# RWKV in-context rate and modified key: affine steps moved from the Vector engine to the Scalar engine

A Trainium2 kernel in raw Bass, reviewed for correctness before it was run.

## The reference

~~~python
import jax, jax.numpy as jnp
from jax import lax
import numpy as np
D_MODEL = 1024
BATCH = 1
SEQ = 512
DEPTH = 1
CHUNK = 64
RWKV_HEADS = 16
RWKV_HEAD_DIM = 64
RWKV_DIM = RWKV_HEADS * RWKV_HEAD_DIM
DECAY_LORA = 64
ICL_LORA = 64
GATE_LORA = 128
RWKV_COLS = 3 * RWKV_DIM + DECAY_LORA + ICL_LORA + GATE_LORA
RWKV_SPLITS = (RWKV_DIM, 2 * RWKV_DIM, 3 * RWKV_DIM, 3 * RWKV_DIM + DECAY_LORA, 3 * RWKV_DIM + DECAY_LORA + ICL_LORA)
GN_EPS = 64e-5
ATT_HQ = 16
ATT_HKV = 4
ATT_GROUP = ATT_HQ // ATT_HKV
ATT_DH = 64
WINDOW = 128
WINDOW_CHUNKS = WINDOW // CHUNK
Q_COLS = ATT_HQ * ATT_DH
KV_COLS = ATT_HKV * ATT_DH
QKV_COLS = Q_COLS + 2 * KV_COLS
N_BRANCH = 2
GATE_COLS = N_BRANCH * D_MODEL
IN_COLS = RWKV_COLS + QKV_COLS + GATE_COLS
D_FF = 2816
CONV_WIDTH = 3
RMS_EPS = 1e-6
NEG_INF = -1e30
kernel_name = 'hybrid_rwkv7_swa_sink_convffn'
def rmsnorm(x, g):
    xf = x.astype(jnp.float32)
    y = xf * lax.rsqrt(jnp.mean(xf * xf, axis=-1, keepdims=True) + RMS_EPS)
    return (y * g.astype(jnp.float32)).astype(x.dtype)
def token_shift(z):
    return jnp.pad(z[:, :-1], ((0, 0), (1, 0), (0, 0)))
def rwkv7_time_mix(z, mu, w0, w2, a0, a2, g2, k_k, k_a, r_k, lnx_w, lnx_b):
    B, T, _ = z.shape
    f32 = jnp.float32
    z = z + (token_shift(z) - z) * mu
    r, k, v, zw, za, zg = jnp.split(z, RWKV_SPLITS, axis=-1)
    w_log = -jax.nn.softplus(-(w0 + jnp.tanh(zw) @ w2).astype(f32)) - 0.5
    decay = jnp.exp(-jnp.exp(w_log))
    a = jax.nn.sigmoid((a0 + za @ a2).astype(f32))
    g = jax.nn.sigmoid(zg) @ g2
    def heads(t):
        return t.reshape(B, T, RWKV_HEADS, RWKV_HEAD_DIM)
    kf = k.astype(f32)
    kk = heads(kf * k_k.astype(f32))
    kk = kk / jnp.maximum(jnp.sqrt(jnp.sum(kk * kk, axis=-1, keepdims=True)), 1e-12)
    k_mod = kf * (1.0 + (a - 1.0) * k_a.astype(f32))
    rh, wh, kh, vh, ah = heads(r.astype(f32)), heads(decay), heads(k_mod), heads(v.astype(f32)), heads(a)
    def tm(t):
        return jnp.swapaxes(t, 0, 1)
    def step(S, inp):
        r_t, w_t, k_t, v_t, aa_t, bb_t = inp
        sa = jnp.einsum('bhvk,bhk->bhv', S, aa_t)
        S = S * w_t[:, :, None, :] + sa[..., None] * bb_t[:, :, None, :] + v_t[..., None] * k_t[:, :, None, :]
        y_t = jnp.einsum('bhvk,bhk->bhv', S, r_t)
        return S, y_t
    S0 = jnp.zeros((B, RWKV_HEADS, RWKV_HEAD_DIM, RWKV_HEAD_DIM), f32)
    _, y = lax.scan(step, S0, (tm(rh), tm(wh), tm(kh), tm(vh), tm(-kk), tm(kk * ah)))
    y = tm(y)
    mean = jnp.mean(y, axis=-1, keepdims=True)
    var = jnp.mean(jnp.square(y - mean), axis=-1, keepdims=True)
    y = (y - mean) * lax.rsqrt(var + GN_EPS)
    y = y.reshape(B, T, RWKV_DIM) * lnx_w.astype(f32) + lnx_b.astype(f32)
    bonus = jnp.sum(rh * kh * r_k.astype(f32), axis=-1, keepdims=True) * vh
    y = (y + bonus.reshape(B, T, RWKV_DIM)) * g.astype(f32)
    return y.astype(z.dtype)
def window_sink_attention(q, k, v, sink):
    B, T, _ = q.shape
    f32 = jnp.float32
    n_chunks = T // CHUNK
    qb = q.reshape(B, n_chunks, CHUNK, ATT_HKV, ATT_GROUP, ATT_DH).astype(f32)
    kb = k.reshape(B, n_chunks, CHUNK, ATT_HKV, ATT_DH).astype(f32)
    vb = v.reshape(B, n_chunks, CHUNK, ATT_HKV, ATT_DH).astype(f32)
    pad = ((0, 0), (WINDOW_CHUNKS - 1, 0), (0, 0), (0, 0), (0, 0))
    kp = jnp.pad(kb, pad)
    vp = jnp.pad(vb, pad)
    keys = jnp.concatenate([kp[:, i:i + n_chunks] for i in range(WINDOW_CHUNKS)], axis=2)
    vals = jnp.concatenate([vp[:, i:i + n_chunks] for i in range(WINDOW_CHUNKS)], axis=2)
    key_chunk = (jnp.arange(n_chunks)[:, None] - (WINDOW_CHUNKS - 1)
                 + jnp.repeat(jnp.arange(WINDOW_CHUNKS), CHUNK)[None, :])
    valid = key_chunk >= 0
    s = jnp.einsum('bcqhgd,bckhd->bchgqk', qb, keys) * (ATT_DH ** -0.5)
    s = jnp.where(valid[None, :, None, None, None, :], s, NEG_INF)
    sink_logit = jnp.broadcast_to(sink.astype(f32).reshape(ATT_HKV, ATT_GROUP)[None, None, :, :, None, None],
                                  s.shape[:-1] + (1,))
    p = jax.nn.softmax(jnp.concatenate([s, sink_logit], axis=-1), axis=-1)[..., :-1]
    o = jnp.einsum('bchgqk,bckhd->bcqhgd', p, vals)
    return o.reshape(B, T, Q_COLS).astype(q.dtype)
def conv_ffn(h, w_up, conv_w, conv_b, w_down):
    T = h.shape[1]
    u = h @ w_up
    up = jnp.pad(u, ((0, 0), (CONV_WIDTH - 1, 0), (0, 0)))
    c = conv_b + sum(conv_w[i] * up[:, i:i + T] for i in range(CONV_WIDTH))
    gate, val = jnp.split(c, 2, axis=-1)
    return (jax.nn.silu(gate) * val) @ w_down
def setup_inputs(seed: int = 0) -> dict:
    key = jax.random.key(seed)
    ks = jax.random.split(key, 32)
    f32 = jnp.float32
    L = DEPTH
    def nrm(k, shape, scale):
        return jax.random.normal(k, shape, f32) * scale
    return {
        'x': nrm(ks[0], (BATCH, SEQ, D_MODEL), 1.0),
        'norm1_g': 1.0 + nrm(ks[1], (L, D_MODEL), 0.05),
        'w_in': nrm(ks[2], (L, D_MODEL, IN_COLS), D_MODEL ** -0.5),
        'rwkv_mu': jax.random.uniform(ks[3], (L, RWKV_COLS), f32),
        'w0': jax.random.uniform(ks[4], (L, RWKV_DIM), f32, -6.0, 0.0),
        'w2': nrm(ks[5], (L, DECAY_LORA, RWKV_DIM), 0.1),
        'a0': nrm(ks[6], (L, RWKV_DIM), 0.5),
        'a2': nrm(ks[7], (L, ICL_LORA, RWKV_DIM), ICL_LORA ** -0.5),
        'g2': nrm(ks[8], (L, GATE_LORA, RWKV_DIM), GATE_LORA ** -0.5),
        'k_k': 0.85 + nrm(ks[9], (L, RWKV_DIM), 0.05),
        'k_a': 1.0 + nrm(ks[10], (L, RWKV_DIM), 0.05),
        'r_k': nrm(ks[11], (L, RWKV_HEADS, RWKV_HEAD_DIM), 0.1),
        'lnx_w': 1.0 + nrm(ks[12], (L, RWKV_DIM), 0.05),
        'lnx_b': nrm(ks[13], (L, RWKV_DIM), 0.02),
        'b_qkv': nrm(ks[14], (L, QKV_COLS), 0.02),
        'attn_sink': nrm(ks[15], (L, ATT_HQ), 1.0),
        'gate_b': nrm(ks[16], (L, GATE_COLS), 0.1),
        'w_proj_a': nrm(ks[17], (L, RWKV_DIM, D_MODEL), RWKV_DIM ** -0.5),
        'w_proj_b': nrm(ks[18], (L, Q_COLS, D_MODEL), Q_COLS ** -0.5),
        'w_out': nrm(ks[19], (L, D_MODEL, D_MODEL), D_MODEL ** -0.5),
        'norm2_g': 1.0 + nrm(ks[20], (L, D_MODEL), 0.05),
        'w_up': nrm(ks[21], (L, D_MODEL, 2 * D_FF), D_MODEL ** -0.5),
        'conv_w': nrm(ks[22], (L, CONV_WIDTH, 2 * D_FF), CONV_WIDTH ** -0.5),
        'conv_b': nrm(ks[23], (L, 2 * D_FF), 0.02),
        'w_down': nrm(ks[24], (L, D_FF, D_MODEL), D_FF ** -0.5),
        'normf_g': 1.0 + nrm(ks[25], (D_MODEL,), 0.05),
    }
def reference(x, norm1_g, w_in, rwkv_mu, w0, w2, a0, a2, g2, k_k, k_a, r_k, lnx_w, lnx_b,
              b_qkv, attn_sink, gate_b, w_proj_a, w_proj_b, w_out, norm2_g, w_up, conv_w,
              conv_b, w_down, normf_g):
    for l in range(DEPTH):
        h = rmsnorm(x, norm1_g[l])
        z = h @ w_in[l]
        z_rwkv, z_qkv, z_gate = jnp.split(z, (RWKV_COLS, RWKV_COLS + QKV_COLS), axis=-1)
        z_qkv = z_qkv + b_qkv[l]
        q, k, v = jnp.split(z_qkv, (Q_COLS, Q_COLS + KV_COLS), axis=-1)
        gates = jax.nn.sigmoid(z_gate + gate_b[l])
        g_a, g_b = jnp.split(gates, N_BRANCH, axis=-1)
        y_a = rwkv7_time_mix(z_rwkv, rwkv_mu[l], w0[l], w2[l], a0[l], a2[l], g2[l],
                             k_k[l], k_a[l], r_k[l], lnx_w[l], lnx_b[l]) @ w_proj_a[l]
        y_b = window_sink_attention(q, k, v, attn_sink[l]) @ w_proj_b[l]
        x = x + (g_a * y_a + g_b * y_b) @ w_out[l]
        x = x + conv_ffn(rmsnorm(x, norm2_g[l]), w_up[l], conv_w[l], conv_b[l], w_down[l])
    return rmsnorm(x, normf_g)
_drawn_inputs = setup_inputs
def setup_inputs(seed=0):
    import zlib
    import numpy as np
    out = dict(_drawn_inputs(seed))
    spreads = {}
    factors = {'w2': 4.484,
     'k_k': 4.216,
     'k_a': 3.26,
     'lnx_w': 3.757,
     'lnx_b': 8.0,
     'b_qkv': 4.393,
     'attn_sink': 8.0,
     'gate_b': 4.425,
     'conv_b': 4.033}
    for name, (base, spread) in spreads.items():
        noise = np.random.default_rng([zlib.crc32(name.encode()), seed]).standard_normal(out[name].shape)
        drawn = base * np.exp(spread * noise) if base else spread * noise
        out[name] = __import__('jax').numpy.asarray(drawn.astype(out[name].dtype))
    for name, factor in factors.items():
        out[name] = (out[name] * factor).astype(out[name].dtype)
    return out
~~~

## The kernel before

This version passed the check below.

Parts that the change does not touch are left out, as marked.

~~~python
from contextlib import ExitStack, contextmanager
import numpy as np
import concourse.bass as bass
from concourse import mybir
F32 = mybir.dt.float32
F32R = mybir.dt.float32r
F16 = mybir.dt.float16
U32 = mybir.dt.uint32
ALU = mybir.AluOpType
ACT = mybir.ActivationFunctionType
AX = mybir.AxisListType.X
P = 128
T = 512
D = 1024
KT = D // P
NT = T // P
C = 128
HD = 64
PAIRS = 8
DFF = 2816
FT = DFF // P
RW = 3328
QKV = 1536
AC = 64
LEVELS = 7
CHAINED = 14
HALF_EXP = float(-0.5 * np.exp(-0.5))
NEG = -1e30
RAW, HL = 4, 2
N_AUX, N_QKV, N_RKV, N_GATE, N_PROJ, N_OUT, N_UP = 0, 2, 14, 38, 54, 70, 78
N_DOWN = N_UP + 2 * FT
N_END = N_DOWN + 3 * KT
DOWN_K = (8, 8, FT - 16)
PARAMS, N_PAR = {}, 0
for _name, _n in (("g1", 8), ("gn2", 8), ("mu", 26), ("w0", 8), ("a0", 8), ("kk", 8), ("ka", 8),
                  ("rk", 8), ("lw", 8), ("lb", 8), ("bq", 12), ("bg", 16),
                  ("cw0", 2 * FT), ("cw1", 2 * FT), ("cw2", 2 * FT), ("cb", 2 * FT)):
    PARAMS[_name] = (N_PAR, _n)
    N_PAR += _n
PAR_ROWS = (126, 88, 88)
class Chain:
    def __init__(self, eng, sem):
        self.eng, self.sem, self.base, self.k = eng, sem, 0, 0
    def __call__(self, ins):
        self.k += 1
        ins.then_inc(self.sem, 1)
        self.eng.wait_ge(self.sem, self.base + self.k)
# ... lines 48 to 55 left out
def build(nc, x, norm1_g, w_in, rwkv_mu, w0, w2, a0, a2, g2, k_k, k_a, r_k, lnx_w, lnx_b,
          b_qkv, attn_sink, gate_b, w_proj_a, w_proj_b, w_out, norm2_g, w_up, conv_w,
          conv_b, w_down, normf_g, out):
    with ExitStack() as ctx:
        def sb(name, shape, dt=F32):
            return ctx.enter_context(nc.sbuf_tensor(name, shape, dt))
        def sem(name):
            return ctx.enter_context(nc.semaphore(name))
        ident = sb("ident", [P, P])
        ident16 = sb("ident16", [P, P], F16)
        nident16 = sb("nident16", [P, P], F16)
        headones = sb("headones", [P, P])
        headmean = sb("headmean", [P, P])
        ones = sb("ones", [P, P])
        level_mask = sb("level_mask", [P, LEVELS, P], F16)
        causal = sb("causal", [P, 2 * C])
        notstart = sb("notstart", [P, T])
        notfirst = sb("notfirst", [P, AC * 9])
        par = sb("par", [P, N_PAR])
        col = {name: par[:, o:o + n] for name, (o, n) in PARAMS.items()}
        omu = sb("omu", [P, 26])
        whalf = sb("whalf", [P, KT])
        ahalf = sb("ahalf", [P, KT])
        eps_col = sb("eps_col", [P, 2])
        sink = sb("sink", [P, 8])
        lora = sb("lora", [P, D])
        g2s = sb("g2s", [P, D])
        lora_w_in = sb("lora_w_in", [P, T])
        lora_a_in = sb("lora_a_in", [P, T])
        lora_g_in = sb("lora_g_in", [P, T])
        raw = sb("raw", [P, RAW, KT, P])
        whi = sb("whi", [P, HL, KT, P], F32R)
        wlo = sb("wlo", [P, HL, KT, P], F32R)
        stat = sb("stat", [P, 16])
        carrier = sb("carrier", [P, 8])
        spare = sb("spare", [P, 1])
        arena_bytes = (nc.sbuf_top - nc.sbuf_base - 64) // 32 * 32
        arena = sb("arena", [P, arena_bytes // 4])
        base = nc.lookup_mloc(arena).addr
        K = 1024
        def size(shape, dt):
            return (int(np.prod(shape[1:])) * (2 if dt == F16 else 4) + 31) // 32 * 32
        def at(off, name, shape, dt=F32):
            assert off + size(shape, dt) <= arena_bytes, name
            return nc.alloc_sbuf_tensor_at(name, shape, dt, offset=base + off)
        def taker(off, end):
            place = [off]
            def take(name, shape, dt=F32):
                t = at(place[0], name, shape, dt)
                place[0] += size(shape, dt)
                assert place[0] <= end, name
                return t
            return take
        XHL, ZR, QR, KVR = 0, 32 * K, 80 * K, 96 * K
        WR = KVR + 2 * 2 * (T + AC) * 4
# ... lines 111 to 148 left out
        kkn = take("kkn", [P, T])
        kmod = take("kmod", [P, T])
        t0 = take("t0", [P, T])
        t1 = take("t1", [P, T])
        t2 = take("t2", [P, T])
        btok = take("btok", [P, NT, P])
        ktok = take("ktok", [P, NT, P])
# ... lines 156 to 195 left out
        gates = nc.dram_tensor("gates_scratch", (16, P, T), F32, kind="Internal").ap()
        ps = [ctx.enter_context(nc.psum_tensor(f"ps{b}", [P, T], F32)) for b in range(8)]
# ... lines 198 to 224 left out
        vwin_in = sem("vwin_in")
        vtok_ps = sem("vtok_ps")
        vtok_ready = sem("vtok_ready")
        sc_ready = sem("sc_ready")
        exp_done = sem("exp_done")
        probs_ready = sem("probs_ready")
        pt_ps = sem("pt_ps")
        pt_ready = sem("pt_ready")
        o_ps = sem("o_ps")
        o_done = sem("o_done")
        lora_copied = sem("lora_copied")
        g2_copied = sem("g2_copied")
        pair_done = sem("pair_done")
        lora_ps = sem("lora_ps")
        sq_ready = sem("sq_ready")
        ss_ps = sem("ss_ps")
        norm_ready = sem("norm_ready")
        kex_ready = sem("kex_ready")
        kn_ps = sem("kn_ps")
        kqn_ready = sem("kqn_ready")
        tanh_ready = sem("tanh_ready")
        rel_ready = sem("rel_ready")
        exps_ready = sem("exps_ready")
        ops_ready = sem("ops_ready")
        hats_ready = sem("hats_ready")
        kmod_ready = sem("kmod_ready")
        removed_ready = sem("removed_ready")
        end_ready = sem("end_ready")
        rk_product = sem("rk_product")
        rk_ready = sem("rk_ready")
        g_ps = sem("g_ps")
        g_ready = sem("g_ready")
        tok_ps = sem("tok_ps")
        tok_ready = sem("tok_ready")
        vp_ready = sem("vp_ready")
        n1_ready = sem("n1_ready")
        n2_ready = sem("n2_ready")
        v_ps = sem("v_ps")
        v_ready = sem("v_ready")
        y_ps = sem("y_ps")
        y_start = sem("y_start")
        y_ready = [sem(f"y_ready{g}") for g in range(2)]
        x_ps = sem("x_ps")
# ... lines 268 to 326 left out
        def flat(ap):
            return ap.rearrange("p a b -> p (a b)")
        def low_half(t, lv):
            return t.rearrange("p (x b c) -> p x b c", b=2, c=1 << lv)[:, :, 0, :]
        def high_half(t, lv):
            return t.rearrange("p (x b c) -> p x b c", b=2, c=1 << lv)[:, :, 1, :]
        def load_values(n, b):
            return (n - b) * 8 + 32
# ... lines 335 to 409 left out
        def _(pool):
# ... lines 411 to 418 left out
            pool.memset(eps_col[:, 0:1], 1e-6).then_inc(consts, 1)
            for name, src in (("ka", k_a[0]), ("rk", r_k[0].rearrange("h d -> (h d)")),
                              ("lw", lnx_w[0]), ("lb", lnx_b[0])):
                o, n = PARAMS[name]
# ... lines 423 to 433 left out
            chain(pool.memset(lora_a_in[0:HD, :], 0.0))
            chain(pool.memset(kb[:, :, 0:AC], 0.0))
            chain(pool.memset(vb[:, :, 0:AC], 0.0))
            chain(pool.memset(kc[0:HD, :, 1, :], 0.0))
            chain(pool.memset(vtok[:, :, 1:3, :], 0.0))
            pool.memset(kc[HD:P, :, 0, :], 0.0).then_inc(consts, 1)
            pool.dma_start(lora[0:HD, :], w2[0]).then_inc(misc_in, 16)
            pool.dma_start(lora[HD:P, :], a2[0]).then_inc(misc_in, 16)
            pool.dma_start(g2s[:, :], g2[0]).then_inc(misc_in, 16)
            sv = attn_sink[0].rearrange("(half g ii b) -> b g ii half", half=2, g=2, ii=2)
            for b in range(2):
                for u in range(4):
                    g, ii = divmod(u, 2)
                    src = sv[b][g][ii:ii + 1].to_broadcast([HD, 2])
                    pool.dma_start(sink[b * HD:(b + 1) * HD, 2 * u:2 * u + 2], src,
                                   allow_slow_non_contiguous=True).then_inc(misc_in, 16)
            pool.wait_ge(consts, 2)
            diagonal(ident16, 1.0)
            diagonal(nident16, -1.0)
            chain(pool.memset(eps_col[:, 1:2], 64e-5))
            chain(pool.memset(ones[:, :], 1.0))
            for t, value in ((headones, 1.0), (headmean, 1.0 / HD)):
                chain(pool.memset(t[:, :], 0.0))
                for h in range(2):
                    chain(pool.memset(t[h * HD:(h + 1) * HD, h * HD:(h + 1) * HD], value))
            chain(pool.memset(causal[:, :], 1.0))
            for o, op in ((0, ALU.is_gt), (C, ALU.is_ge)):
                chain(pool.affine_select(out=causal[:, o:o + C], in_=causal[:, o:o + C],
                                         compare_op=op, fill=0.0, base=0, pattern=[[1, C]],
                                         channel_multiplier=-1))
            chain(pool.memset(level_mask[:, :, :], 0.0))
            for lv in range(LEVELS):
                m = 1 << lv
                view = level_mask[:, lv, :].rearrange("p (a b c) -> p a b c", b=2, c=m)[:, :, 0, :]
                chain(pool.memset(view, 1.0))
                n = P // (2 * m)
                chain(pool.affine_select(out=view, in_=view, compare_op=ALU.is_ge, fill=0.0,
                                         base=-m, pattern=[[-2 * m, n], [0, m]],
                                         channel_multiplier=1))
                chain(pool.affine_select(out=view, in_=view, compare_op=ALU.is_ge, fill=0.0,
                                         base=2 * m - 1, pattern=[[2 * m, n], [0, m]],
                                         channel_multiplier=-1))
            chain(pool.memset(notstart[:, :], 1.0))
# ... lines 477 to 494 left out
            def remainder(p):
                pool.wait_ge(n1_ready, p + 1)
                pool.tensor_tensor(n2[:, :, :, :], gb[:, :, :, 0:C], n1[:, :, :, :], ALU.subtract)\
                    .then_inc(n2_ready, 1)
            def to_chunk_end(n):
                k_p = z[:, bass.ds(n + 8, 1), :].rearrange("p a t -> p (a t)")
                pool.wait_ge(kmod_ready, n + 1)
                pool.tensor_tensor(k_p, z[:, bass.ds(n, 1), :].rearrange("p a t -> p (a t)"),
                                   kmod[:, :], ALU.mult).then_inc(rk_product, 1)
                pool.wait_ge(exps_ready, n + 1)
                pool.tensor_tensor(t0[:, :].rearrange("p (j t) -> p j t", t=C),
# ... lines 506 to 509 left out
                pool.wait_ge(removed_ready, n + 1)
                pool.tensor_tensor(t2[:, :], t1[:, :], t0[:, :], ALU.mult)
                pool.tensor_tensor(t0[:, :], kmod[:, :], t0[:, :], ALU.mult)\
                    .then_inc(hats_ready, 1)
            pool.wait_ge(misc_in, 16 * 11)
# ... lines 515 to 566 left out
        def _(act):
# ... lines 568 to 586 left out
            act.activation(stat[:, 4:8], stat[:, 0:4], ACT.Sqrt, scale=1.0 / D,
                           bias=eps_col[:, 0:1]).then_inc(x_sq, 1)
            act.wait_ge(par_t, 1)
            act.activation(par[:, :], ps[7][:, 0:N_PAR], ACT.Copy).then_inc(par_ready, 1)
# ... lines 591 to 593 left out
            for k in range(KT):
                act.wait_ge(x_t, k + 1)
                act.activation(xh[:, k, :], ps[2 + k % 4][:, :], ACT.Copy,
                               scale=col["g1"][:, k:k + 1]).then_inc(xh_ready, 1)
            def keep(dst, n, bank, mt):
                act.wait_ge(slot_done, n + 1)
# ... lines 600 to 610 left out
            act.activation(lora_g_in[:, :], mixed[:, 1, :], ACT.Sigmoid)
            def biased(dst, n, bank, func, bias):
                act.wait_ge(slot_done, n + 1)
                act.activation(dst, ps[bank][:, :], func, bias=bias).then_inc(ps_free, 1)
            oq = PARAMS["bq"][0]
            act.wait_ge(ps_free, N_QKV)
# ... lines 617 to 641 left out
            def exponentials(c):
                act.wait_ge(sc_ready, c + 1)
                for u in range(8):
                    act.activation(sc[:, u, :], sc[:, u, :], ACT.Exp, bias=nmx[:, u:u + 1],
                                   accum_out=den[:, u:u + 1])
                act.activation(es[:, :], es[:, :], ACT.Exp).then_inc(exp_done, 1)
# ... lines 648 to 665 left out
            act.wait_ge(ps_free, N_GATE)
            def pcol(name, n):
                return par[:, bass.ds(n + PARAMS[name][0], 1)]
            def key_square(n):
                act.activation(t2[:, :], z[:, bass.ds(n + 8, 1), :], ACT.Square,
                               scale=pcol("kk", n)).then_inc(sq_ready, 1)
                act.activation(vfix[:, :], z[:, bass.ds(n + 16, 1), :], ACT.Copy)
            def attend(i, c, w, follow=2):
                def gate_tile(u):
                    n = i * 4 + N_GATE + 2 * w + u
                    act.wait_ge(gst_free[u], c + 1)
                    biased(gst[:, u, :], n, u, ACT.Identity,
                           par[:, bass.ds(i * 4 + og + 2 * w + u, 1)])
                if follow == 0:
# ... lines 680 to 698 left out
                if follow == 0:
                    return
                gate_tile(1)
            og = PARAMS["bg"][0]
            with act.Fori(0, 3) as i:
                for w in range(2):
                    attend(i, i * 2 + w, w)
            attend(3, 6, 0, follow=1)
            attend(3, 7, 1, follow=0)
            def key_norm(n):
                act.wait_ge(ss_ps, n + 1)
                act.activation(knorm[:, :], ps[6][:, 0:2 * NT], ACT.Sqrt).then_inc(norm_ready, 1)
            def key_norm_back(n):
                act.wait_ge(kn_ps, n + 1)
                act.activation(kqn[:, :], ps[6][:, :], ACT.Copy).then_inc(kqn_ready, 1)
            def decay_tanh(n):
                act.wait_ge(lora_ps, n * 2 + 1)
                act.activation(t0[:, :], ps[5][:, :], ACT.Tanh, scale=0.5,
                               bias=whalf[:, bass.ds(n, 1)]).then_inc(tanh_ready, 1)
            def rate_tanh(n):
                act.wait_ge(lora_ps, n * 2 + 2)
                act.activation(t1[:, :], ps[7][:, :], ACT.Tanh, scale=0.5,
                               bias=ahalf[:, bass.ds(n, 1)]).then_inc(tanh_ready, 1)
            def exponentials_of(n, par2):
                act.wait_ge(rel_ready, n + 1)
                cum = wcum[:, :].rearrange("p (j t) -> p j t", t=C)
                act.activation(e[:, :, 1:C + 1], t0[:, :].rearrange("p (j t) -> p j t", t=C), ACT.Exp)
                act.activation(e[:, :, 0:1], cum[:, :, C // 2 - 1:C // 2], ACT.Exp, scale=-1.0)
                act.activation(em[:, par2, :].unsqueeze(2), cum[:, :, C // 2 - 1:C // 2], ACT.Exp)
                act.activation(dtot[:, par2, :].unsqueeze(2), cum[:, :, C - 1:C], ACT.Exp)
                act.activation(ei[:, :], t0[:, :], ACT.Exp, scale=-1.0).then_inc(exps_ready, 1)
                table(ACT.Sqrt)
            def norm_head(d):
                act.wait_ge(out_ps, d + 1)
                act.activation(ysb[:, :], ps[6][:, :], ACT.Copy).then_inc(y_copied, 1)
            def norm_square(d):
                act.wait_ge(yc_ready, d + 1)
                act.activation(ysq[:, :], ysb[:, :], ACT.Square).then_inc(ysq_ready, 1)
            def deviation(d):
                act.wait_ge(var_ps, d + 1)
                act.activation(ystd[:, :], ps[4][:, 0:2 * NT], ACT.Sqrt, bias=eps_col[:, 1:2])\
                    .then_inc(std_ready, 1)
            def copies(n, d):
                if d is not None:
                    norm_head(d)
                act.wait_ge(g_ready, n * 8 + 4)
                act.activation(n1[:, :, :, :], gb[:, :, :, 0:C], ACT.Copy).then_inc(n1_ready, 1)
                if d is not None:
                    norm_square(d)
                act.wait_ge(tok_ps, n + 1)
                act.activation(flat(btok), ps[0][:, :], ACT.Copy).then_inc(tok_ready, 1)
                act.activation(flat(ktok), ps[1][:, :], ACT.Copy).then_inc(tok_ready, 1)
            def group(t, g):
                return t[:, 2 * g:2 * g + 2].rearrange("p j h t -> p (j h t)")
            def invert(n, par2, d, following=True):
                def transposed(lv):
# ... lines 755 to 760 left out
                for lv in range(LEVELS):
                    if lv:
                        transposed(lv - 1)
                        act.wait_ge(y_ps, n * (2 * LEVELS - 2) + (2 * lv - 1))
                        act.activation(low_half(group(yy, 0), lv), low_half(ps[0][:, :], lv),
                                       ACT.Copy).then_inc(y_ready[0], 1)
                    if lv == 0 and d is not None:
                        deviation(d)
                    if lv == 3 and following:
                        key_norm(n + 1)
                        table(ACT.Tanh)
                    if lv == 2:
                        act.wait_ge(rk_product, n + 1)
                        act.activation(z[:, bass.ds(n + 8, 1), :], z[:, bass.ds(n + 8, 1), :],
                                       ACT.Copy, scale=pcol("rk", n)).then_inc(rk_ready, 1)
                    if lv == 5 and following:
                        decay_tanh(n + 1)
# ... lines 778 to 797 left out
            exponentials_of(0, 0)
            copies(0, None)
            key_square(1)
            invert(0, 0, None)
            with act.Fori(0, 3) as i:
                step(i * 2 + 1, 1)
# ... lines 804 to 844 left out
            act.wait_ge(tot_ps, 1)
            act.activation(stat[:, 0:NT], ps[2][:, 0:NT], ACT.Sqrt, scale=1.0 / D,
                           bias=eps_col[:, 0:1]).then_inc(rms_ready, 1)
            for k in range(KT):
                act.wait_ge(xs_ready, k + 1)
                act.activation(xnh[:, k, :], sq1[:, k % 2, :], ACT.Copy,
                               scale=col["gn2"][:, k:k + 1]).then_inc(xnh_ready, 1)
            with act.Fori(0, FT // 2) as i:
                for u in range(4):
# ... lines 854 to 856 left out
                    c, half = (cg, cv)[u % 2], (u % 2) * FT
                    act.activation(c[:, :], ps[u % 2][:, :], ACT.Identity,
                                   scale=par[:, bass.ds(j + (PARAMS["cw2"][0] + half), 1)],
                                   bias=par[:, bass.ds(j + (PARAMS["cb"][0] + half), 1)])\
                        .then_inc(half_read, 1)
                    if u % 2 == 0:
# ... lines 863 to 883 left out
            act.wait_ge(ysum_ready, 1)
            act.activation(stat[:, 4:8], stat[:, 0:4], ACT.Sqrt, scale=1.0 / D,
                           bias=eps_col[:, 0:1]).then_inc(y_rms, 1)
            act.wait_ge(ysum_ready, 2)
            act.wait_ge(y_gained, KT)
            for j in (1, 3):
                act.activation(yt[:, j, :], yt[:, j, :], ACT.Copy, scale=stat[:, 8 + j:9 + j])\
                    .then_inc(out_ready[1], 1)
        @block.vector
        def _(dve):
            chain = Chain(dve, dve_chain)
            def split(n, b, hb):
                dve.wait_ge(w_hi, n + 1)
                dve.tensor_tensor(flat(wlo[:, hb]), flat(raw[:, b]), flat(whi[:, hb]).bitcast(F32),
                                  ALU.subtract).then_inc(w_lo, 1)
            def lo_part(dst, src, hi, s, k):
                dve.tensor_tensor(dst, src, hi.bitcast(F32), ALU.subtract).then_inc(s, k)
            dve.wait_ge(x_sq, 1)
            chain(dve.reciprocal(stat[:, 8:12], stat[:, 4:8]))
            for j in range(NT):
                dve.tensor_scalar(xt[:, j, :], xt[:, j, :], stat[:, 8 + j:9 + j], None, ALU.mult)\
                    .then_inc(x_scaled, 1)
            dve.wait_ge(par_ready, 1)
            dve.tensor_scalar(whalf[:, :], col["w0"], 0.5, None, ALU.mult)
            dve.tensor_scalar(ahalf[:, :], col["a0"], 0.5, None, ALU.mult)
            dve.tensor_scalar(omu[:, :], col["mu"], -1.0, 1.0, ALU.mult, ALU.add)\
                .then_inc(par_ready, 1)
            split(0, 0, 0)
            split(1, 1, 1)
            for k in range(KT):
                dve.wait_ge(xh_ready, k + 1)
                dve.scalar_tensor_tensor(xl[:, k, :], ps[2 + k % 4][:, :], col["g1"][:, k:k + 1],
                                         xh[:, k, :].bitcast(F32), ALU.mult, ALU.subtract)\
                    .then_inc(xl_ready, 1)
            om = PARAMS["mu"][0]
            def shift(dst, n, bank, mt):
                dve.wait_ge(half_read, n + 1 if isinstance(n, int) and n < 2 else n - (N_RKV - 2) + 1)
                dve.scalar_tensor_tensor(dst[:, 1:T], ps[bank][:, 0:T - 1],
                                         par[:, bass.ds(mt + om, 1)], dst[:, 1:T], ALU.mult,
                                         ALU.add).then_inc(ps_free, 1)
            split(2, 2, 0)
            shift(mixed[:, 0, :], 0, 0, 24)
            split(3, 3, 1)
            shift(mixed[:, 1, :], 1, 1, 25)
            with dve.Fori(0, 3) as i:
                for u in range(4):
                    split(i * 4 + N_QKV + u + 2, u % RAW, u % 2)
            def maxima(c):
                mask = notfirst[:, bass.ds(c * AC, P)].unsqueeze(1).to_broadcast([P, 4, P])
                dve.wait_ge(scores_ps, c + 1)
                for g in range(2):
                    last = dve.tensor_tensor(sc[:, 4 * g:4 * g + 4, :],
                                             ps[2 + g][:, :].rearrange("p (u k) -> p u k", k=P),
                                             mask, ALU.add)
                chain(last)
                chain(dve.tensor_reduce(mx[:, :], sc[:, :, :], AX, ALU.max))
                chain(dve.tensor_tensor(mx[:, :], mx[:, :], sink[:, :], ALU.max))
                dve.tensor_scalar(nmx[:, :], mx[:, :], -1.0, None, ALU.mult)
                dve.tensor_tensor(es[:, :], sink[:, :], mx[:, :], ALU.subtract)\
                    .then_inc(sc_ready, 1)
            def normalise(c):
                dve.wait_ge(exp_done, c + 1)
                chain(dve.tensor_tensor(den[:, :], den[:, :], es[:, :], ALU.add))
                chain(dve.reciprocal(den[:, :], den[:, :]))
                dve.tensor_tensor(sc[:, :, :], sc[:, :, :],
# ... lines 949 to 981 left out
            attend(3, 7, 1, last=True)
            def pcol(name, n):
                return par[:, bass.ds(n + PARAMS[name][0], 1)]
            def tile(n):
                return z[:, bass.ds(n, 1), :].rearrange("p a t -> p (a t)")
            def chunks(t):
                return t.rearrange("p (j t) -> p j t", t=C)
            def decays(n):
                dve.wait_ge(tanh_ready, n * 2 + 1)
                chain(dve.tensor_scalar(t0[:, :], t0[:, :], 1.0, HALF_EXP, ALU.add, ALU.mult))
                chain(dve.tensor_tensor_scan(wcum[:, :], notstart[:, :], t0[:, :], 0.0,
                                             ALU.mult, ALU.add))
                dve.tensor_tensor(chunks(t0[:, :]), chunks(wcum[:, :]),
                                  chunks(wcum[:, :])[:, :, C // 2 - 1:C // 2].to_broadcast(
                                      [P, NT, C]), ALU.subtract).then_inc(rel_ready, 1)
            def prepare(n, par2):
                r_p, k_p = tile(n), tile(n + 8)
                def key():
                    dve.wait_ge(kqn_ready, n + 1)
                    dve.scalar_tensor_tensor(kkn[:, :], k_p, pcol("kk", n), kqn[:, :], ALU.mult,
                                             ALU.mult)
                def rates():
                    dve.wait_ge(tanh_ready, n * 2 + 2)
                    chain(dve.tensor_scalar(t1[:, :], t1[:, :], 0.5, 0.5, ALU.mult, ALU.add))
                def factor():
                    chain(dve.tensor_scalar(t2[:, :], t1[:, :], 1.0, pcol("ka", n), ALU.subtract,
                                            ALU.mult))
                def modified():
                    dve.scalar_tensor_tensor(kmod[:, :], t2[:, :], 1.0, k_p, ALU.add, ALU.mult)\
                        .then_inc(kmod_ready, 1)
                def removed():
                    chain(dve.tensor_tensor(t1[:, :], kkn[:, :], t1[:, :], ALU.mult))
                def a_tilde():
                    dve.wait_ge(exps_ready, n + 1)
                    if isinstance(n, int) and n == 0:
                        dve.wait_ge(consts, 3)
                        for u in range(2):
                            dve.wait_ge(gst_free[u], 9)
                    dve.scalar_tensor_tensor(ar[:, par2, :, 0:C], chunks(kkn[:, :]), -1.0,
                                             e[:, :, 0:C], ALU.mult, ALU.mult)\
                        .then_inc(removed_ready, 1)
                def r_tilde():
                    dve.tensor_tensor(ar[:, par2, :, C:2 * C], chunks(r_p), e[:, :, 1:C + 1],
                                      ALU.mult)
                def padded(dst, src, h, last=False):
                    def piece():
                        hs = slice(h * HD, (h + 1) * HD)
                        ins = dve.tensor_tensor(dst[hs, h, :], src[hs, :], ei[hs, :], ALU.mult)
                        if last:
                            ins.then_inc(ops_ready, 1)
                    return piece
                return [key, rates, factor, modified, removed, a_tilde, r_tilde,
                        padded(bp, t1, 0), padded(bp, t1, 1), padded(kp, kmod, 0),
                        padded(kp, kmod, 1, last=True)]
            def value_tokens(n):
                dve.wait_ge(tok_ps, n + 1)
                dve.tensor_copy(vp[:, :, 0:4:3, :],
                                ps[2][:, :].rearrange("p (j h v) -> p j h v", h=2, v=HD))\
                    .then_inc(vp_ready, 1)
            def spread(dst, src):
                return dve.tensor_copy(dst[:, :].rearrange("p (u v) -> p u v", v=HD),
                                       src[:, :].unsqueeze(2).to_broadcast([P, 2 * NT, HD]))
            def key_norms(n):
                dve.wait_ge(norm_ready, n + 1)
                chain(dve.tensor_scalar(knorm[:, :], knorm[:, :], 1e-12, None, ALU.max))
                chain(dve.reciprocal(knorm[:, :], knorm[:, :]))
                spread(kqn, knorm).then_inc(kex_ready, 1)
            def deviations(d):
                dve.wait_ge(std_ready, d + 1)
                chain(dve.reciprocal(ystd[:, :], ystd[:, :]))
                spread(ysq, ystd).then_inc(vex_ready, 1)
            def masked(n, f):
                dst = (gb, gk)[f // 4][:, f % 4]
# ... lines 1055 to 1060 left out
            def centre(d):
                dve.wait_ge(mean_ps, d + 1)
                dve.tensor_tensor(ysb[:, :], ysb[:, :], ps[4][:, :], ALU.subtract)\
                    .then_inc(yc_ready, 1)
            def add_bonus(d):
                dve.wait_ge(bonus_ps, d + 1)
                chain(dve.tensor_tensor(tile(d + 8), tile(d + 16), ps[5][:, :], ALU.mult))
            def scaled_output(d):
                dve.wait_ge(rstd_ps, d + 1)
                chain(dve.scalar_tensor_tensor(ysb[:, :], ysb[:, :], pcol("lw", d), ps[4][:, :],
                                               ALU.mult, ALU.mult))
            def with_bonus(d):
                chain(dve.scalar_tensor_tensor(ysb[:, :], ysb[:, :], pcol("lb", d), tile(d + 8),
                                               ALU.add, ALU.add))
            def gated(d):
                dve.wait_ge(gmul_ps, d + 1)
                dve.tensor_tensor(tile(d), ysb[:, :], ps[7][:, :], ALU.mult).then_inc(pair_done, 1)
            def invert(n, d, following=True):
                for lv in range(LEVELS):
# ... lines 1080 to 1095 left out
                    if lv == 0:
                        for g in range(2):
# ... lines 1098 to 1100 left out
                            dve.tensor_tensor(yg, vg, ident16[:, :].unsqueeze(1).to_broadcast(
                                [P, 4, C]), ALU.add).then_inc(y_start, 1)
                    else:
                        yg = low_half(yy[:, 2:4].rearrange("p j h t -> p (j h t)"), lv)
                        dve.wait_ge(y_ps, n * (2 * LEVELS - 2) + 2 * lv)
                        dve.tensor_tensor(yg, low_half(ps[2][:, :], lv), yg, ALU.add)\
                            .then_inc(y_ready[1], 1)
                    if lv == 1 and d is not None:
                        deviations(d)
                    if lv == 4 and following:
                        key_norms(n + 1)
                    if lv >= 2 and lv < 6 and d is not None:
                        (add_bonus, scaled_output, with_bonus, gated)[lv - 2](d)
                if following:
                    decays(n + 1)
                for g in range(2):
                    dve.wait_ge(n_ps, n * 2 + g + 1)
                    dve.tensor_tensor(xf[:, 2 * g:2 * g + 2].rearrange("p j h t -> p (j h t)"),
                                      ps[2 * g][:, :],
                                      xx[:, 2 * g:2 * g + 2].rearrange("p j h t -> p (j h t)"),
                                      ALU.add).then_inc(xf_ready, 1)
            def scan(d, par2, pieces):
                pieces = list(pieces)
# ... lines 1124 to 1187 left out
            with dve.Fori(0, 4) as i:
                for u in range(4):
# ... lines 1190 to 1196 left out
                    else:
# ... lines 1198 to 1200 left out
                        dve.tensor_tensor(ta[:, u // 2, :], ta[:, u // 2, :], gs[:, u // 2, 1, :],
                                          ALU.add).then_inc(mix_ready, 1)
                        dve.wait_ge(mh_ready, m + 1)
                        lo_part(ml[:, bass.ds(m, 1), :], ta[:, u // 2, :].unsqueeze(1),
# ... lines 1205 to 1235 left out
            with chain.loop(FT // 2, 4) as i:
                for u in range(4):
# ... lines 1238 to 1245 left out
                    dve.scalar_tensor_tensor(
                        c[:, 2:T], ps[u % 2][:, 0:T - 2],
                        par[:, bass.ds(j + (PARAMS["cw0"][0] + half), 1)], c[:, 2:T],
                        ALU.mult, ALU.add).then_inc(ps_free, 1)
                    if u % 2:
                        dve.wait_ge(ps_free, n + 1)
# ... lines 1252 to 1255 left out
                        dve.tensor_tensor(hl[:, bass.ds(j, 1), :], cv[:, :],
                                          hh[:, bass.ds(j, 1), :].bitcast(F32),
                                          ALU.subtract).then_inc(hl_ready, 1)
            dve.wait_ge(gf_in, 16)
            def gained(t, b):
# ... lines 1261 to 1283 left out
            dve.wait_ge(y_sq, KT)
            dve.tensor_reduce(stat[:, 0:4], ysums[:, :, :], AX, ALU.add).then_inc(ysum_ready, 1)
            dve.wait_ge(y_rms, 1)
            dve.reciprocal(stat[:, 8:12], stat[:, 4:8]).then_inc(ysum_ready, 1)
# ... lines 1288 to 1293 left out
        def _(pe):
            def product(n, hb, bank, hi, lo, kn=KT, first=True, last=True, tile_n=None,
                        before_last=None, ready=None):
                pe.wait_ge(w_lo, n + 1)
# ... lines 1298 to 1328 left out
            for n in range(2):
                product(n, n % 2, n % 2, xs(xh), xs(xl),
                        ready=(lambda k: pe.wait_ge(xl_ready, k + 1)) if n == 0 else None)
            def tiles(i, n0):
                for u in range(4):
# ... lines 1334 to 1404 left out
            def key_sums(n):
                pe.wait_ge(sq_ready, n + 1)
                by_token(6, t2, headones).then_inc(ss_ps, 1)
            def key_norms(n):
                pe.wait_ge(kex_ready, n + 1)
# ... lines 1410 to 1598 left out
            with pe.Fori(0, 2) as i:
                for u in range(4):
# ... lines 1601 to 1606 left out
                    product(n, u % 2, u % 2, xs(mh), xs(ml), tile_n=n, before_last=residual,
                            ready=(lambda k: pe.wait_ge(ml_ready, k + 1)) if u == 0 else None)
            pe.wait_ge(acc_ready, 9)
            for j in range(NT):
# ... lines 1611 to 1618 left out
            with pe.Fori(0, FT // 2) as i:
                for u in range(4):
                    n = i * 4 + N_UP + u
                    product(n, u % 2, u % 2, xs(xnh), xs(xnl), tile_n=n,
                            ready=(lambda k: pe.wait_ge(xnl_ready, k + 1)) if u == 0 else None)
            def turn_output(t, b):
                pe.wait_ge(ps_free, t + (N_DOWN + 1))
# ... lines 1626 to 1641 left out
_INS = ["x", "norm1_g", "w_in", "rwkv_mu", "w0", "w2", "a0", "a2", "g2", "k_k", "k_a", "r_k",
        "lnx_w", "lnx_b", "b_qkv", "attn_sink", "gate_b", "w_proj_a", "w_proj_b", "w_out",
        "norm2_g", "w_up", "conv_w", "conv_b", "w_down", "normf_g"]
def kernel(**inputs):
# ... lines 1646 to 1649 left out
    for name in _INS:
        a = np.ascontiguousarray(inputs[name])
        arrays[f"in_{name}"] = a
        args.append(nc.dram_tensor(f"in_{name}", a.shape, mybir.dt.from_np(a.dtype),
                                   kind="ExternalInput").ap())
    args.append(nc.dram_tensor("out", (1, T, D), F32, kind="ExternalOutput").ap())
# ... lines 1656 to 1658 left out
~~~

## The change

The change takes two full-width elementwise passes per head pair off the Vector engine. After the rate tanh, the Scalar engine now produces the rate, `0.5*tanh + 0.5`, and the key factor `1 + (a-1)*k_a`. It writes the factor as `tanh*kahalf + kabase`, using per-channel columns prepared once at the start. The Vector engine then needs one multiply to form `kmod`, its piece list loses `rates` and `factor`, and `CHAINED` drops by two to match.

~~~diff
--- before.py
+++ after.py
@@ -22,9 +22,9 @@
 RW = 3328
 QKV = 1536
 AC = 64
 LEVELS = 7
-CHAINED = 14
+CHAINED = 12
 HALF_EXP = float(-0.5 * np.exp(-0.5))
 NEG = -1e30
 RAW, HL = 4, 2
 N_AUX, N_QKV, N_RKV, N_GATE, N_PROJ, N_OUT, N_UP = 0, 2, 14, 38, 54, 70, 78
@@ -75,9 +75,12 @@
         col = {name: par[:, o:o + n] for name, (o, n) in PARAMS.items()}
         omu = sb("omu", [P, 26])
         whalf = sb("whalf", [P, KT])
         ahalf = sb("ahalf", [P, KT])
+        kahalf = sb("kahalf", [P, KT])
+        kabase = sb("kabase", [P, KT])
         eps_col = sb("eps_col", [P, 2])
+        half_col = sb("half_col", [P, 1])
         sink = sb("sink", [P, 8])
         lora = sb("lora", [P, D])
         g2s = sb("g2s", [P, D])
         lora_w_in = sb("lora_w_in", [P, T])
@@ -242,8 +245,9 @@
         kex_ready = sem("kex_ready")
         kn_ps = sem("kn_ps")
         kqn_ready = sem("kqn_ready")
         tanh_ready = sem("tanh_ready")
+        rate_ready = sem("rate_ready")
         rel_ready = sem("rel_ready")
         exps_ready = sem("exps_ready")
         ops_ready = sem("ops_ready")
         hats_ready = sem("hats_ready")
@@ -451,8 +455,9 @@
             diagonal(ident16, 1.0)
             diagonal(nident16, -1.0)
             chain(pool.memset(eps_col[:, 1:2], 64e-5))
             chain(pool.memset(ones[:, :], 1.0))
+            chain(pool.memset(half_col[:, :], 0.5))
             for t, value in ((headones, 1.0), (headmean, 1.0 / HD)):
                 chain(pool.memset(t[:, :], 0.0))
                 for h in range(2):
                     chain(pool.memset(t[h * HD:(h + 1) * HD, h * HD:(h + 1) * HD], value))
@@ -717,9 +722,14 @@
                                bias=whalf[:, bass.ds(n, 1)]).then_inc(tanh_ready, 1)
             def rate_tanh(n):
                 act.wait_ge(lora_ps, n * 2 + 2)
                 act.activation(t1[:, :], ps[7][:, :], ACT.Tanh, scale=0.5,
-                               bias=ahalf[:, bass.ds(n, 1)]).then_inc(tanh_ready, 1)
+                               bias=ahalf[:, bass.ds(n, 1)]).then_inc(rate_ready, 1)
+                act.wait_ge(rate_ready, n + 1)
+                act.activation(t2[:, :], t1[:, :], ACT.Identity, scale=kahalf[:, bass.ds(n, 1)],
+                               bias=kabase[:, bass.ds(n, 1)])
+                act.activation(t1[:, :], t1[:, :], ACT.Identity, scale=0.5,
+                               bias=half_col[:, 0:1]).then_inc(tanh_ready, 1)
             def exponentials_of(n, par2):
                 act.wait_ge(rel_ready, n + 1)
                 cum = wcum[:, :].rearrange("p (j t) -> p j t", t=C)
                 act.activation(e[:, :, 1:C + 1], t0[:, :].rearrange("p (j t) -> p j t", t=C), ACT.Exp)
@@ -905,8 +915,10 @@
                     .then_inc(x_scaled, 1)
             dve.wait_ge(par_ready, 1)
             dve.tensor_scalar(whalf[:, :], col["w0"], 0.5, None, ALU.mult)
             dve.tensor_scalar(ahalf[:, :], col["a0"], 0.5, None, ALU.mult)
+            dve.tensor_scalar(kahalf[:, :], col["ka"], 0.5, None, ALU.mult)
+            dve.tensor_scalar(kabase[:, :], col["ka"], -0.5, 1.0, ALU.mult, ALU.add)
             dve.tensor_scalar(omu[:, :], col["mu"], -1.0, 1.0, ALU.mult, ALU.add)\
                 .then_inc(par_ready, 1)
             split(0, 0, 0)
             split(1, 1, 1)
@@ -999,17 +1011,11 @@
                 def key():
                     dve.wait_ge(kqn_ready, n + 1)
                     dve.scalar_tensor_tensor(kkn[:, :], k_p, pcol("kk", n), kqn[:, :], ALU.mult,
                                              ALU.mult)
-                def rates():
+                def modified():
                     dve.wait_ge(tanh_ready, n * 2 + 2)
-                    chain(dve.tensor_scalar(t1[:, :], t1[:, :], 0.5, 0.5, ALU.mult, ALU.add))
-                def factor():
-                    chain(dve.tensor_scalar(t2[:, :], t1[:, :], 1.0, pcol("ka", n), ALU.subtract,
-                                            ALU.mult))
-                def modified():
-                    dve.scalar_tensor_tensor(kmod[:, :], t2[:, :], 1.0, k_p, ALU.add, ALU.mult)\
-                        .then_inc(kmod_ready, 1)
+                    dve.tensor_tensor(kmod[:, :], t2[:, :], k_p, ALU.mult).then_inc(kmod_ready, 1)
                 def removed():
                     chain(dve.tensor_tensor(t1[:, :], kkn[:, :], t1[:, :], ALU.mult))
                 def a_tilde():
                     dve.wait_ge(exps_ready, n + 1)
@@ -1029,9 +1035,9 @@
                         ins = dve.tensor_tensor(dst[hs, h, :], src[hs, :], ei[hs, :], ALU.mult)
                         if last:
                             ins.then_inc(ops_ready, 1)
                     return piece
-                return [key, rates, factor, modified, removed, a_tilde, r_tilde,
+                return [key, modified, removed, a_tilde, r_tilde,
                         padded(bp, t1, 0), padded(bp, t1, 1), padded(kp, kmod, 0),
                         padded(kp, kmod, 1, last=True)]
             def value_tokens(n):
                 dve.wait_ge(tok_ps, n + 1)
~~~

## The check

The check is the build for the chip, then a run in the instruction-level simulator with its race detector on. The run must end, and the outputs must be finite and agree with the reference within bounds. The ways it can end:

A. it passes
B. a data race: two accesses to the same memory (SBUF, PSUM or DRAM) that nothing orders, a PSUM bank conflict among them
C. a semaphore race: a wait that different increments can meet, or an increment or clear that is not ordered with a wait and can change what the wait sees
D. deadlock or hang: instructions wait on each other for ever, whether the build finds the cycle, the simulator stops, or the run times out
E. NaN or inf turns up in an output or on the way
F. wrong values: finite, but they differ from the reference by more than the check allows
G. a read of memory that was never written or still holds another tile's data, or an access out of bounds
H. the build refuses the kernel: no space, an operand or instruction that the hardware rules do not allow, or a check of the builder such as low-precision accumulation
I. the chip stops the program with an error

## The review, before the run

**Numerics.** With `a = 0.5*t + 0.5`, `1 + (a-1)*ka` equals `(1 - 0.5*ka) + 0.5*ka*t`. `kabase` is `ka*-0.5 + 1` and `kahalf` is `0.5*ka`, so this is exact algebra. Identity with pointer scale and bias is already used in the FFN. Safe.

**New columns.** `kahalf` and `kabase` are written between `ahalf` and `omu`. The `par_ready` increment sits on `omu`, the last of the group, so ACT sees them whenever it may see `ahalf`. `half_col` is a chained Pool memset placed before `headones`. PE needs `headones` for `key_sums`, and ACT's `key_norm` waits on that `ss_ps`. Safe if the hidden ACT prologue keeps `key_norm` ahead of `rate_tanh`.

**ACT sequence in `rate_tanh`.** Tanh writes `t1` and increments `rate_ready`. `act.wait_ge(rate_ready, n + 1)` then covers ACT's own read-after-write, with one increment per pair. The in-place `t1` rewrite is write-after-read on one engine, as Pool already does with `t0`. `tanh_ready` still gains two per pair, and its second increment sits on the last activation, so `t2` is complete too.

**`t2` reuse.**
- `key_square(n)` writes it and PE reads it.
- ACT passes `ss_ps` in `key_norm` before the new write.
- DVE reads it in `modified` after `tanh_ready >= 2n+2`.
- Pool overwrites it only after `removed_ready`.
- ACT's next `key_square` follows its `tok_ps` wait.

These are ordered.

**`kmod`, `z[n+8]`.** `kmod_ready` is still on `modified`, which follows `key`, so Pool's overwrite of the key tile comes after both reads.

**Chain count.** Two `chain(...)` calls vanish and 14 becomes 12. Consistent.

**Space.** About 96 bytes per partition leave the arena. The layout's slack is not visible, so a small risk remains.

**Least trusted: `kkn` inside `prepare`.** `key` writes it with a bare `dve.scalar_tensor_tensor(kkn[:, :], ...)`, with neither an increment nor a chain. `removed` reads it: `chain(dve.tensor_tensor(t1[:, :], kkn[:, :], t1[:, :], ALU.mult))`.

In the old list two chained pieces, `rates` and `factor`, lay between. Each waited for its own completion on `dve_chain`. Since DVE completes in order, that also proved `key` finished.

The new order is `key, modified, removed`. `modified` is not chained. Its wait, `dve.wait_ge(tanh_ready, n * 2 + 2)`, is met by ACT, and ACT's path to that increment does not depend on `key`. Its own increment, `kmod_ready`, is awaited by Pool and not by DVE. `removed` waits for nothing before it starts; its chain wait comes afterwards, which protects only `a_tilde` and the `padded` pieces.

So the write and read of the 512 columns of `kkn` are a same-engine read-after-write with no semaphore between them. The Trainium skill's VectorE page says the pipeline drain does not make such a pair safe and that a semaphore does. It also reports that one intervening DVE op removed the staleness on silicon, so values might survive. A detector that follows semaphores has no edge, however. The rest of the kernel orders every visible pair of this kind, through `chain`, a self-wait such as the new `rate_ready`, or another engine.

Could the hidden `scan` supply an edge? It interleaves pieces with its own work, so a wait might fall between `key` and `removed` for later pairs. Pair 0 has no earlier scan to hide in. The `n == 0` branch in `a_tilde` shows its pieces run as a prologue, most likely back to back, with `decays(0)` already done because `a_tilde` needs `exps_ready`. There `key`, `modified` and `removed` follow each other directly.

**Deadlock.** No new cross-engine wait is added, and `rate_ready` is met by the preceding instruction.

Chances: A 15%, B 73%, C 1%, D 2%, E 1%, F 3%, G 1%, H 3%, I 1%.

Forecast: B

## The result

The version failed with a data race.

~~~text
RaceCondition: Single-core race (core 0)
READ(kkn_84) without proper synchronization with prior op WRITE(kkn_84) which is DVE instruction #187, but this READ is only synchronized with DVE instructions through #185.
Prior Instruction I-2834 : DVE TensorScalarPtr wait:S[kqn_ready]>=1 out=[dt.float32@kkn_84_set:[[512, 128], [1, 512]]] in=[dt.float32@z_51_set+4096:[[12288, 128], [1, 512]], dt.float32@par_set+58:[[302, 128], [1, 1]], dt.float32@kqn_79_set:[[512, 128], [1, 512]]] op0=AluOpType.mult reverse0=False op1=AluOpType.mult reverse1=False apply_transpose=False is_tensor_scalar_addr=False is_scalar_tensor_tensor=True is_tensor_tensor_scan=False negate_second_output=False 
Current Instruction I-2837 : DVE TensorTensor out=[dt.float32@t1_87_set:[[512, 128], [1, 512]]] in=[dt.float32@kkn_84_set:[[512, 128], [1, 512]], dt.float32@t1_87_set:[[512, 128], [1, 512]]] op=AluOpType.mult  update:S[dve_chain]++1
~~~

## The repair

A later version passed the same check. Against the failing version:

~~~diff
--- before.py
+++ after.py
@@ -17,19 +17,19 @@
 C = 128
 HD = 64
 PAIRS = 8
 DFF = 2816
 FT = DFF // P
 RW = 3328
 QKV = 1536
 AC = 64
 LEVELS = 7
-CHAINED = 12
+CHAINED = 13
 HALF_EXP = float(-0.5 * np.exp(-0.5))
 NEG = -1e30
 RAW, HL = 4, 2
 N_AUX, N_QKV, N_RKV, N_GATE, N_PROJ, N_OUT, N_UP = 0, 2, 14, 38, 54, 70, 78
 N_DOWN = N_UP + 2 * FT
 N_END = N_DOWN + 3 * KT
 DOWN_K = (8, 8, FT - 16)
 PARAMS, N_PAR = {}, 0
 for _name, _n in (("g1", 8), ("gn2", 8), ("mu", 26), ("w0", 8), ("a0", 8), ("kk", 8), ("ka", 8),
@@ -1004,20 +1004,20 @@
                 chain(dve.tensor_tensor_scan(wcum[:, :], notstart[:, :], t0[:, :], 0.0,
                                              ALU.mult, ALU.add))
                 dve.tensor_tensor(chunks(t0[:, :]), chunks(wcum[:, :]),
                                   chunks(wcum[:, :])[:, :, C // 2 - 1:C // 2].to_broadcast(
                                       [P, NT, C]), ALU.subtract).then_inc(rel_ready, 1)
             def prepare(n, par2):
                 r_p, k_p = tile(n), tile(n + 8)
                 def key():
                     dve.wait_ge(kqn_ready, n + 1)
-                    dve.scalar_tensor_tensor(kkn[:, :], k_p, pcol("kk", n), kqn[:, :], ALU.mult,
-                                             ALU.mult)
+                    chain(dve.scalar_tensor_tensor(kkn[:, :], k_p, pcol("kk", n), kqn[:, :],
+                                                   ALU.mult, ALU.mult))
                 def modified():
                     dve.wait_ge(tanh_ready, n * 2 + 2)
                     dve.tensor_tensor(kmod[:, :], t2[:, :], k_p, ALU.mult).then_inc(kmod_ready, 1)
                 def removed():
                     chain(dve.tensor_tensor(t1[:, :], kkn[:, :], t1[:, :], ALU.mult))
                 def a_tilde():
                     dve.wait_ge(exps_ready, n + 1)
                     if isinstance(n, int) and n == 0:
                         dve.wait_ge(consts, 3)
~~~

## Which parts matter

Each of these was run through the same check:

- only the part of the repair at lines 26 to 26 (from `CHAINED = 12`) of the failing version: was refused by the build ("AssertionError: the body uses the chain 24 times /   line 1662, in kernel: build(nc, *args) /   line 902, in build: @block.vector")
- only the part of the repair at lines 1013 to 1014 (from `dve.scalar_tensor_tensor(kkn[:, :], k_p, pcol("kk", n), kqn[:, :], ALU`) of the failing version: was refused by the build ("AssertionError: the body uses the chain 26 times /   line 1662, in kernel: build(nc, *args) /   line 902, in build: @block.vector")

## Why

The fault is a missing order on the Vector engine between the write of `kkn` in `key` and its read in `removed`.

`key` issues a bare `dve.scalar_tensor_tensor(kkn[:, :], ...)` with no increment and no wait after it. `removed` is `chain(dve.tensor_tensor(t1[:, :], kkn[:, :], t1[:, :], ALU.mult))`. A `chain` call increments `dve_chain` and then waits, so it orders what comes after `removed`. It does nothing for what comes before.

In the version before, the piece list ran `key, rates, factor, modified, removed`. Both `rates` and `factor` were chained, and each wait for their completion also covered the earlier `key`. The change deleted these two pieces because their arithmetic moved to the Scalar engine, and the order that `kkn` relied on went with them.

The new list is `key, modified, removed`. `modified` waits on `tanh_ready`, which ACT raises without regard to `key`. It increments `kmod_ready`, which no printed DVE line waits on.

The message places this in pair 0:
- The write waits for `S[kqn_ready]>=1`, which is `n + 1` with `n = 0`.
- Its input starts at `z_51_set+4096`, which is tile 8 of 512 columns, so `n + 8` with `n = 0`.
- Its scalar is at `par_set+58`. The sum 8+8+26+8+8 is the offset of `kk`, again with `n = 0`.

The current instruction prints no `wait:` field, only `update:S[dve_chain]++1`. The write is DVE instruction #187, and the read is ordered only through #185. That fits `decays(0)`: the chained scan would be #185 and the unchained subtraction with `rel_ready` #186. The lines that call these pieces for pair 0 are left out, so those two numbers are an inference.

The repair wraps the write in `key` in `chain(...)`. DVE now waits for that write on `dve_chain` before it issues `modified` and `removed`. This is a real order and not a silencing of the check.

The `CHAINED` line adds no wait of its own. It keeps the declared number of chain uses equal to the real one. With only `CHAINED = 13`, the build reports that "the body uses the chain 24 times". With only the `chain(...)`, it reports 26. Both figures fit a body with two pairs, at 12 and 13 uses each. So each line needs the other to build, and the `chain(...)` is the one that removes the race.

The failing version had a consistent 12, so that assertion passes while an order is missing.

The repair leaves `kahalf`, `kabase`, `half_col`, `rate_ready` and the two new Identity activations as they were. The passing run shows that none of them had to change.

The check stopped at pair 0, so the evidence does not settle whether work interleaved by `scan` would have ordered later pairs. Waiting on `kmod_ready` at the head of `removed` should also order the pair, since `modified` follows `key`; not run.

## On a chip

Probably little harm, but nothing guarantees it: the Trainium skill's VectorE page says the pipeline drain does not make a same-engine read-after-write safe, and that its measured stale reads went away with one intervening DVE op, a place that `modified` holds here in piece order. If the read did come early, part of `kkn` would be read stale, giving wrong values in `t1` and so in `bp`; for pair 0 the stale bytes are whatever that memory held before. This rests on that page and the code; no chip run is shown.

## The review in hindsight

The review named both the fault and the letter. The deciding step was asking what the deleted pieces had ordered besides their own data: "two chained pieces, `rates` and `factor`, lay between", and "`modified` is not chained". It then closed the ways out one by one: the `tanh_ready` wait comes from ACT, `kmod_ready` is awaited by Pool, and the chain wait of `removed` comes after the read.

It also judged pair 0 to be the exposed one, since that pair has no earlier `scan` to hide in. The message places the reported race in that pair, with `S[kqn_ready]>=1`; it says nothing of later pairs.

Its "14 becomes 12. Consistent." was right as a count, and the refused part-repairs bear it out. It did not take that agreement as proof of order.

## What to carry to other kernels

When a change deletes or moves an instruction that carried a wait, list every earlier access on that engine which the wait also covered, whether or not it signals another engine, and check that whatever depends on it still has an edge. Chaining a reader protects only what follows it; the writer, or a compute instruction after the writer on the same in-order engine, has to be awaited, or the engine explicitly drained, before the reader starts. A builder's count of chain uses can agree while an order is gone. The first pass of a pipelined loop deserves its own trace, because there is less interleaved work whose waits could cover a gap.
